# A change to a kernel

A Trainium2 kernel in raw Bass. Each change is traced through the code before it is run; then its result is given, and at the end why.

## The inputs

From the reference program:

~~~python
D_MODEL = 1024
BATCH = 1
SEQ = 2048
DEPTH = 1
PL_DIM = 256
MIX_WIDTH = D_MODEL
DIFF_WIDTH = MIX_WIDTH // 2
RWKV_WIDTH = MIX_WIDTH - DIFF_WIDTH
DIFF_HEAD_DIM = 64
DIFF_HEADS = DIFF_WIDTH // (2 * DIFF_HEAD_DIM)
RWKV_HEAD = 64
RWKV_HEADS = RWKV_WIDTH // RWKV_HEAD
D_DECAY_LORA = 64
D_AAA_LORA = 64
D_GATE_LORA = 160
IN_COLS = 3 * DIFF_WIDTH + 3 * RWKV_WIDTH
ROPE_THETA = 10000.0
Q_BLOCK = 128
NORM_EPS = 1e-6
SUBLN_EPS = 1e-5
GN_EPS = 64e-5
N_GROUPS = 4
EXPERTS_PER_GROUP = 8
N_EXPERTS = N_GROUPS * EXPERTS_PER_GROUP
TOP_K = 2
D_EXPERT = 512
MOE_BLOCK = 128
MAX_POS_OFFSET = 1024
kernel_name = "hymba_diffattn_rwkv7_hmoe_block"
~~~

The reference program's inputs, by name, type and shape:

~~~text
x: float32 [1, 2048, 1024]
p: float32 [1, 1, 2048, 256]
positions: int32 [1, 2048]
attn_norm_g: float32 [1, 1024]
w_in: float32 [1, 1024, 3072]
q_norm_g: float32 [1, 64]
k_norm_g: float32 [1, 64]
lambda_q1: float32 [1, 64]
lambda_k1: float32 [1, 64]
lambda_q2: float32 [1, 64]
lambda_k2: float32 [1, 64]
diff_out_g: float32 [1, 128]
mu_rkv: float32 [1, 3, 512]
mu_wag: float32 [1, 3, 1024]
w0: float32 [1, 512]
w_lora_a: float32 [1, 1024, 64]
w_lora_b: float32 [1, 64, 512]
a0: float32 [1, 512]
a_lora_a: float32 [1, 1024, 64]
a_lora_b: float32 [1, 64, 512]
g_lora_a: float32 [1, 1024, 160]
g_lora_b: float32 [1, 160, 512]
k_k: float32 [1, 512]
k_a: float32 [1, 512]
r_k: float32 [1, 8, 64]
gn_w: float32 [1, 512]
gn_b: float32 [1, 512]
w_out: float32 [1, 1024, 1024]
moe_norm_g: float32 [1, 1024]
w_group: float32 [1, 1024, 4]
w_expert_router: float32 [1, 4, 1024, 8]
w_gate: float32 [1, 32, 1024, 512]
w_up: float32 [1, 32, 1024, 512]
w_down: float32 [1, 32, 512, 1024]
w_pl: float32 [1, 256, 1024]
pl_norm_g: float32 [1, 1024]
pl_gate_norm_g: float32 [1, 1024]
w_pl_gate: float32 [1, 1024, 1024]
~~~

## The kernel

This version passes the check below. Parts that the changes do not touch are left out, as marked.

~~~python
import math
from contextlib import ExitStack, nullcontext
import numpy as np
import concourse.bass as bass
from concourse import mybir
F32 = mybir.dt.float32
I32 = mybir.dt.int32
BF16 = mybir.dt.bfloat16
U32 = mybir.dt.uint32
ALU = mybir.AluOpType
ACT = mybir.ActivationFunctionType
AX = mybir.AxisListType
P = 128
SEQ, D = 2048, 1024
TILES = SEQ // P
KD = D // P
QKV = 1536
RW = 512
# ... lines 19 to 21 left out
DH = 64
# ... lines 23 to 25 left out
BANK = 512
# ... lines 27 to 33 left out
def phase_project(nc, t, ident):
# ... lines 35 to 47 left out
    Z = {key: n for n, key in enumerate(order)}
    NAMES = (("zr",), ("q", "k"), ("v",), ("zk", "zv"))
    BANKS = 4
    def by_scalar(key):
        return key[0] in ("g", "q") or (key[0] == "v" and key[1] % 2 == 0)
    ACT_EV = {key: n + 1 for n, key in enumerate(k for k in order if by_scalar(k))}
    DVE_EV = {key: n + 1 for n, key in enumerate(k for k in order if not by_scalar(k))}
# ... lines 55 to 59 left out
    with ExitStack() as ctx:
        sb = lambda n, s, d=F32: ctx.enter_context(nc.sbuf_tensor(n, s, d))
        sems = []
        def sem(name):
            sems.append(t["semctx"].enter_context(nc.semaphore(name)))
            return sems[-1]
# ... lines 66 to 139 left out
        def _(sp):
# ... lines 141 to 157 left out
            def store(key):
                n, (name, i) = STAGED[key], key
                rows = slice(i * P, (i + 1) * P)
                if name == "v":
                    dst = t["v"][rows, :]
                elif name[0:2] in MIXED:
                    c = MIXED.index(name[0:2])
                    now = t["zn"] if name in MIXED else t["zr"][1:SEQ + 1, :]
                    dst = now[rows, c * BANK:(c + 1) * BANK]
                else:
                    dst = t["lo"][("w", "a", "g").index(name), rows, :]
# ... lines 169 to 271 left out
        def _(act):
# ... lines 273 to 301 left out
            def evac(key):
                act.wait_ge(z_done, Z[key] + 1)
                wait_free_stage(act, key)
                n = STAGED[key]
                nc.scalar.copy(stage[n % Z_STAGES][:], pZ[:, Z[key] % BANKS, :]).then_inc(ev_act, 1)
                act.wait_ge(ev_act, ACT_EV[key])
                act.sem_inc(staged[n % Z_STAGES], 1)
# ... lines 309 to 385 left out
        def _(dve):
# ... lines 387 to 405 left out
            def evac(key):
                n = STAGED[key]
                dve.wait_ge(z_done, Z[key] + 1)
                wait_free_stage(dve, key)
                bank = pZ[:, Z[key] % BANKS, :]
                if key[0] in ("w", "a"):
                    nc.vector.tensor_tensor(stage[n % Z_STAGES][:], bank, bias[:, ("w", "a").index(key[0]), :], ALU.add).then_inc(ev_dve, 1)
                else:
                    nc.vector.tensor_copy(stage[n % Z_STAGES][:], bank).then_inc(ev_dve, 1)
                    dve.wait_ge(ev_dve, DVE_EV[key])
                    dve.sem_inc(staged[n % Z_STAGES], 1)
            def evac_mixed(name, i):
                now, past = STAGED[(name, i)], STAGED[(name + "_past", i)]
                bank = pZ[:, Z[(name, i)] % BANKS, :]
# ... lines 420 to 547 left out
        def _(pe):
# ... lines 549 to 563 left out
            def chunk(p, i, name, c):
                m = p * TILES + i
                bank = free_bank((name, i))
# ... lines 567 to 657 left out
WIDE = BANK + BANK // 2
def phase_attention(nc, t, ident, ahead, spent=()):
# ... lines 660 to 681 left out
    with ExitStack() as ctx:
        sb = lambda n, s, d=F32: ctx.enter_context(nc.sbuf_tensor(n, s, d))
        sems = []
        def sem(name):
            sems.append(t["semctx"].enter_context(nc.semaphore(name)))
            return sems[-1]
# ... lines 688 to 712 left out
        o_out = [sem(f"B_out{s}") for s in range(2)]
# ... lines 714 to 716 left out
        def scores_of(n, w):
            step = BANK if w <= BANK else WIDE
            return pS[n % 2][:, 0:2 * step].rearrange("p (m k) -> p m k", m=2)[:, :, 0:w]
        @block.sync
        def _(sp):
# ... lines 722 to 736 left out
            def load_ahead(i, n):
                name, src = (("sig", t["lo"][0]), ("a", t["lo"][1]), ("z", t["zn"]), ("rkv", t["zr"]))[n]
                sp.dma_start(ahead[name][i][:], src[i * P:(i + 1) * P, :]).then_inc(ahead["z_in"][i], 16)
            def load_params():
                for name in ("k_k", "k_a", "r_k"):
                    src = t[name].rearrange("h n -> (h n)") if name == "r_k" else t[name]
                    sp.dma_start(ahead[name][:], src.partition_broadcast(P)).then_inc(par_in, 16)
            for g in range(G):
                sp.wait_ge(o_done, g + 1)
                sp.dma_start(t["mix"][ROW[g] * P:(ROW[g] + 1) * P, HEAD[g] * P:(HEAD[g] + 1) * P], o_st[g % 2][:]).then_inc(o_out[g % 2], 16)
                if G // 2 <= g < G // 2 + 8:
                    load_ahead((g - G // 2) // 4, g % 4)
# ... lines 749 to 755 stand in the diff
                sp.wait_ge(o_out[s], 16 * (G // 2))
        @block.gpsimd
        def _(pool):
# ... lines 759 to 762 left out
            pool.affine_select(out=mask[:], in_=mask[:], compare_op=ALU.is_ge, fill=MASKED, base=0,
                               pattern=[[-1, P]], channel_multiplier=1).then_inc(consts, 1)
# ... lines 765 to 771 stand in the diff
                pool.wait_ge(par_in, 16 * 8)
                pool.drain()
                pool.tensor_tensor(ahead["kk0"][:], rkv[:, RW:2 * RW], ahead["k_k"][:], ALU.mult)
            pool.wait_ge(gained, 1)
            for g in range(G):
# ... lines 777 to 781 left out
                if g >= 2:
                    pool.wait_ge(o_out[g % 2], (g // 2) * 16)
# ... lines 784 to 909 left out
        def _(pe):
            pe.wait_ge(half, 1)
            def scores(n):
# ... lines 913 to 930 left out
                else:
                    mid = WIDE - BANK
                    tail = product(0, BANK, w, not diag)
                    if diag:
                        tail = add(0, mask_h)
# ... lines 936 to 975 left out
HV = 8
CK = 64
DECAY = math.exp(-0.5)
GN_EPS = 64e-5
LEVELS = (1, 2, 4, 8, 16, 32)
class Events:
    def __init__(self, sem, names):
        self.sem, self.at = sem, {n: k + 1 for k, n in enumerate(names)}
        assert len(self.at) == len(names)
        self.n, self.seen = len(names), 0
    def value(self, name, step):
        return self.nth(self.at[name], step)
    def nth(self, k, step):
        return step * self.n + (self.n + k)
    def in_order(self, name):
# ... lines 991 to 1016 stand in the diff
        same = [other for other in names if bank_of(other) == bank_of(name)]
        if same:
            return same[-1], back
def ahead_inputs(nc, ctx, top):
    sem = lambda n: ctx.enter_context(nc.semaphore(n))
    at = [top + k * KD * BANK * 4 for k in range(2)]
    view = lambda n, cols, k, first: nc.alloc_sbuf_tensor_at(f"{n}{k}", [P, cols], F32, offset=at[k] + first * 4)
# ... lines 1024 to 1030 stand in the diff
    mix_at = nc.sbuf_top
    for n, name in enumerate(("k_k", "k_a", "r_k", "kk0")):
        ahead[name] = nc.alloc_sbuf_tensor_at(f"c_{name}", [P, RW], F32, offset=mix_at + n * RW * 4)
# ... lines 1034 to 1036 left out
def make_masks(pool, ahead, made):
    cst, maskG, maskC, i64, ind, bits = (ahead[n] for n in ("cst", "maskG", "maskC", "i64", "ind", "bits"))
# ... lines 1039 to 1075 left out
def phase_rwkv(nc, t, ident, ahead, spent=()):
    with ExitStack() as ctx:
        sb = lambda n, s, d=F32: ctx.enter_context(nc.sbuf_tensor(n, s, d))
        sem = lambda n: t["semctx"].enter_context(nc.semaphore(n))
        two = lambda n, s, d=F32: [sb(f"{n}{k}", s, d) for k in range(2)]
        z, rkv, sig, a = (ahead[n] for n in ("z", "rkv", "sig", "a")); g = two("c_g", [P, RW])
# ... lines 1082 to 1088 stand in the diff
        cT = two("c_cT", [P, 4, 4, P])
        pc = two("c_pc", [P, 2, 4])
        Bh = [b[:, 0:HV, :].rearrange("p h d -> p (h d)") for b in BA]; AR1 = [b[:, HV:3 * HV, :].rearrange("p (h k) n -> p h k n", k=2) for b in BA]; AR2 = two("c_AR2", [P, HV, 2, CK])
        T = two("c_T", [P, HV, CK])
        TT = two("c_TT", [P, HV, CK]); TP = sb("c_TP", [P, 4, 2, CK]); X = sb("c_X", [P, 2, 4, CK]); IX = sb("c_one_plus_X", [P, 2, 4, CK])
        WU = sb("c_WU", [P, HV, 2, DH]); RpT = sb("c_RpT", [P, 4, P]); Y0 = sb("c_Y0", [P, RW])
# ... lines 1095 to 1103 stand in the diff
        block = ctx.enter_context(nc.Block())
        def bank(name):
            return ps[:, bank_of(name), :]
# ... lines 1107 to 1109 left out
        def steps(eng, body):
            body(-1, 1, {"prep"}, None)
            body(0, 0, {"main", "prep"}, None)
            with eng.Fori(0, (TILES - 2) // 2) as j:
                body(j * 2 + 1, 1, {"main", "tail", "prep"}, j)
                body(j * 2 + 2, 0, {"main", "tail", "prep"}, j)
            body(TILES - 1, 1, {"main", "tail"}, None)
            body(TILES, 0, {"tail"}, None)
        def nth(tile, j, ahead):
            return tile // 2 if isinstance(tile, int) else j + ahead
        def group(name):
            return "tail" if name in TAIL else "prep" if name in PREP else "main"
        def heads(ap):
            return ap.rearrange("p (h d) -> p h d", d=DH)
        @block.sync
        def _(sp):
            for dst, name in ((gn_w, "gn_w"), (gn_b, "gn_b")):
                sp.dma_start(dst[:], t[name].partition_broadcast(P)).then_inc(par, 16)
            def after(e, name, i):
                sp.wait_ge(e.sem, e.value(name, i))
            def load_w_out(h, k, kd):
                p, rows = slice(k * QUARTER, (k + 1) * QUARTER), kd * P + k * QUARTER
                sp.dma_start(ahead["w_out"][h][p, kd, :], t["w_out"][rows:rows + QUARTER, h * BANK:(h + 1) * BANK]).then_inc(ahead["s_w"][h], 16)
            def load_third(i, k, c, dst, name):
# ... lines 1134 to 1140 stand in the diff
                p = slice(k * QUARTER, (k + 1) * QUARTER)
                sp.dma_start(dst[i % 2][p, :], t["lo"][c, i * P + k * QUARTER:i * P + (k + 1) * QUARTER, :]).then_inc(z_in[i % 2], 16)
            def load_g(i, k):
                p = slice(k * P // 2, (k + 1) * P // 2)
                sp.dma_start(g[i % 2][p, :], t["lo"][2, i * P + k * P // 2:i * P + (k + 1) * P // 2, :]).then_inc(g_in[i % 2], 16)
            def store(i, k):
                p = slice(k * P // 2, (k + 1) * P // 2)
                sp.dma_start(t["mix"][(i - 1) * P + k * P // 2:(i - 1) * P + (k + 1) * P // 2, RW:2 * RW], yo[p, :]).then_inc(o_out, 16)
            def store_ends(i):
                after(AC, "P", i - 1)
                sp.dma_start(t["ends"][i], Pt[CK - 1:P:CK, :]).then_inc(ends_out, 16)
            def load_ends(i):
                sp.wait_ge(ends_out, 16 * (i + 1))
                with nc.allow_non_contiguous_dma(reason="4 KB of chunk decays, turned onto the partitions"):
                    sp.dma_start(pc[i % 2][:].rearrange("p c a -> p (c a)"), t["ends"][i].rearrange("c (a p) -> p (c a)", p=P)).then_inc(pc_in[i % 2], 16)
# ... lines 1156 to 1161 left out
            for i in range(TILES):
# ... lines 1163 to 1168 left out
                for k, job in enumerate(("X1a", "X1b", "Wa", "TX1a")):
                    after(PE, job, i)
                    load_third(i + 2, k, 1, z, "zn")
                for k, job in enumerate(("TX1b", "Wb", "Tr1", "X2a")):
# ... lines 1173 to 1207 stand in the diff
            for s in range(2):
                sp.dma_start(ahead["mix"][s][:], t["mix"][s * P:(s + 1) * P, :]).then_inc(ahead["mix_in"][s], 16)
            for i in (TILES - 1, TILES):
# ... lines 1211 to 1215 left out
            sp.wait_ge(o_out, 32 * (TILES + 1))
        @block.gpsimd
        def _(pool):
# ... lines 1219 to 1230 stand in the diff
                        PO.in_order(name)
                        pool.drain().then_inc(PO.sem, 1)
                def mul(out, x0, x1, op=ALU.mult):
                    return lambda: pool.tensor_tensor(out, x0, x1, op)
                real = "prep" in what
# ... lines 1236 to 1255 stand in the diff
                ev("rk", mul(rk[:], rk[:], r_k[:]))
                if real:
                    pool.wait_ge(DV.sem, DV.value("ssk", i))
                ev("rsk", mul(rsk[:], ssk[:], cst[:, 2, :], ALU.pow))
                if real:
                    pool.wait_ge(PE.sem, PE.value("X5b", i - 1)) if not (isinstance(i, int) and i < 0) else None
# ... lines 1262 to 1279 stand in the diff
                    pool.wait_ge(g_in[n], nth(i - 1, j, 0) * 32 + 32)
                    pool.wait_ge(o_out, i * 32)
                    pool.tensor_tensor(yo[:], y[:], gn_w[:], ALU.mult)
# ... lines 1283 to 1285 left out
                    pool.tensor_tensor(yo[:], yo[:], bv[n][:], ALU.add)
                    pool.drain()
                if real:
# ... lines 1289 to 1295 stand in the diff
                n = 1 - s
                def ev(name, make, *waits):
                    if group(name) in what:
                        for e, other in waits:
                            act.wait_ge(e.sem, e.value(other, i))
                        AC.in_order(name)
                        make().then_inc(AC.sem, 1)
                    else:
                        AC.in_order(name)
                        act.drain().then_inc(AC.sem, 1)
                def evac(name, out, src=None, waits=()):
                    b = bank(name)
                    ev(name, lambda: nc.scalar.copy(out, src(b) if src else b), (PE, name), *waits)
# ... lines 1309 to 1312 left out
                def tr(level):
                    evac(f"Tr{level}", TP[:].rearrange("p j c n -> p (j c n)"))
                def w_(f):
                    evac(f"W{f}", WU[:, half(f), :, :].rearrange("p h a d -> p h (a d)"), four)
                def x_(level, f):
                    evac(f"X{level}{f}", X[:, AB.index(f), :, :], narrow)
                def t_(p):
# ... lines 1320 to 1331 stand in the diff
                    act.wait_ge(DV.sem, DV.value("Bh", i - 1)) if not (isinstance(i, int) and i < 0) else None
                    if not (isinstance(i, int) and i < 0):
                        act.wait_ge(ends_out, i * 16 + 16)
                        act.sem_inc(passed, 1)
# ... lines 1336 to 1362 stand in the diff
            dve.wait_ge(cs_p, 1)
            def step(i, s, what, j):
                n = 1 - s
                started = not (isinstance(i, int) and i < 0)
                def ev(name, make, *waits):
                    if group(name) in what:
                        for e, other in waits:
                            dve.wait_ge(e.sem, e.value(other, i))
                        if name[:2] in ("G3", "TX", "X5"):
                            dve.sem_inc(passed, 1)
                        DV.in_order(name)
                        make().then_inc(DV.sem, 1)
                    else:
                        DV.in_order(name)
                        dve.drain().then_inc(DV.sem, 1)
                def fill_T(name, level, f):
                    def make():
# ... lines 1380 to 1383 left out
                def add_to_one(f):
                    def make():
# ... lines 1386 to 1394 left out
                if "main" in what:
                    dve.wait_ge(PO.sem, PO.value("T_init", i - 1))
                if "tail" in what:
                    dve.wait_ge(pc_in[n], nth(i - 1, j, 0) * 16 + 16)
# ... lines 1399 to 1404 stand in the diff
                        return nc.vector.tensor_tensor(dst[:], St[:], pc[n][:, c, :].unsqueeze(2).broadcast_to([P, 4, DH]), ALU.mult)
                    ev(f"S{c}", make, (PE, f"S{c}"))
                for f in AB:
                    fill_T(f"G3{f}", 0, f)
                for f in AB:
                    masked(f"G1{f}", AR1, f)
                for f in AB:
                    masked(f"G2{f}", AR2, f)
# ... lines 1413 to 1455 stand in the diff
                    return nc.vector.tensor_scalar(s1[:], s1[:], 1.0 / DH, None, ALU.mult)
                ev("s1", mean)
                dve.drain()
# ... lines 1459 to 1465 stand in the diff
        def _(pe):
            def step(i, s, what, j):
                n = 1 - s
                first = isinstance(i, int) and i < 0
                def ready(names, waits):
# ... lines 1471 to 1475 left out
                    for e in (AC, DV, PO):
                        at_ = [(-back, e.at[other]) for who, other, back in asked if who is e]
                        if at_:
                            back, n_ = max(at_)
                            pe.wait_ge(e.sem, e.nth(n_, i + back))
# ... lines 1481 to 1487 left out
                def job(name, make, *waits):
                    if not skipped(name):
                        ready((name,), waits)
                        PE.in_order(name)
                        make(bank(name)).then_inc(PE.sem, 1)
                def two_jobs(names, make, *waits):
                    if skipped(names[0]):
                        skipped(names[1])
                        return
                    ready(names, waits)
                    for n_ in range(8):
                        for k, name in enumerate(names):
                            last = make(bank(name), k, n_)
                            if n_ == 7:
                                PE.in_order(name)
                                last.then_inc(PE.sem, 1)
                def each(name, hs, mm, *waits):
                    def make(b):
                        for h in hs:
                            last = mm(b, h)
                        return last
                    job(name, make, *waits)
                def chunked(name, hs, mm, *waits):
                    def make(b):
                        for h in hs:
                            for r in CHUNKS:
                                last = mm(b[r], h, r)
                        return last
                    job(name, make, *waits)
                def cols(b, h, w):
                    return b[:, h * w:(h + 1) * w]
                def at(h):
# ... lines 1520 to 1528 stand in the diff
                        last = nc.tensor.matmul(b[r, (h // 2) * CK:(h // 2 + 1) * CK], cT[s][at(h), h // 2, 0, r], cT[s][at(h), h // 2, 2, r], start=True, stop=True)
                    return last
                def g12(name, kind):
                    def make(b, k, n_):
# ... lines 1533 to 1535 left out
                def tr(level):
                    def make(b):
                        for p in range(4):
                            last = nc.tensor.transpose(b[:, p * P:(p + 1) * P], T[s][:, 2 * p:2 * p + 2, :].rearrange("p h n -> p (h n)"), ident[:])
                        return last
                    job(f"Tr{level}", make, (DV, "G3b" if level == 0 else f"TX{level}b", 0))
                def x_(level, f):
                    r = CHUNKS[AB.index(f)]
                    each(f"X{level}{f}", range(HV), lambda b, h: nc.tensor.matmul(cols(b[at(h)], h // 2, CK), AR1[s][r, h, 0, :], T[s][r, h, :], start=True, stop=True),
                         (DV, "G1b" if level == 1 else f"TX{level - 1}b", 0))
                def tx(level, f):
                    def make(b):
                        for h in hs_of(f):
                            for c, r in enumerate(CHUNKS):
                                pair = (TP[at(h), h // 2, c, :], X[at(h), c, h // 2, :]) if level < 5 else (IX[at(h), c, h // 2, :], TP[at(h), h // 2, c, :])
                                last = nc.tensor.matmul(cols(b[r], h // 2, CK), *pair, start=True, stop=True)
                        return last
# ... lines 1553 to 1559 stand in the diff
                def nn(b, c, h):
                    r, out, hc = CHUNKS[c], b[at(h), (h // 2) * DH:(h // 2 + 1) * DH], slice(h * DH, h * DH + DH)
                    nc.tensor.matmul(out, Bh[n][r, hc], WU[r, h, 1, :], start=True, stop=False)
                    return nc.tensor.matmul(out, Kh[n][r, hc], V[n][r, hc], start=False, stop=True)
                def y0(b, h):
                    for r in CHUNKS:
                        nc.tensor.matmul(cols(b[r], h, DH), AR1[n][r, h, 1, :], WU[r, h, 1, :], start=True, stop=False)
                    for r in CHUNKS:
                        last = nc.tensor.matmul(cols(b[r], h, DH), AR2[n][r, h, 1, :], V[n][r, h * DH:(h + 1) * DH], start=False, stop=True)
# ... lines 1569 to 1575 stand in the diff
                def d_(b, h, r):
                    return nc.tensor.matmul(cols(b, h, DH), AR2[s][r, h, 0, :], V[s][r, h * DH:(h + 1) * DH], start=True, stop=True)
                def t_(p):
                    def make(b):
# ... lines 1580 to 1586 stand in the diff
                def level(l):
                    tr(l - 1); x_(l, "a"); x_(l, "b")
                def filled(l):
# ... lines 1590 to 1600 stand in the diff
            for i in range(1, TILES - 1):
                step(i, i % 2, {"main", "tail", "prep"}, None)
# ... lines 1603 to 1640 left out
def matmul_split(nc, out, lhsT, rhs, steps, start=True, stop=True):
# ... lines 1642 to 1663 left out
def phase_out(nc, t, ident, logits, emb, ahead):
    with ExitStack() as ctx:
        sb = lambda n, s, d=F32: ctx.enter_context(nc.sbuf_tensor(n, s, d))
        sem = lambda n: t["semctx"].enter_context(nc.semaphore(n))
# ... lines 1668 to 1676 left out
        s_w = ahead["s_w"]; w_high = sem("D_w_high"); w_low = sem("D_w_low"); s_par = sem("D_params")
        mix_in = ahead["mix_in"]; x_in = [sem(f"D_x_in{s}") for s in range(2)]
# ... lines 1679 to 1681 left out
        passed = t["passed"]
        block = ctx.enter_context(nc.Block())
        @block.sync
        def _(sp):
# ... lines 1686 to 1697 left out
            def step(i, s):
# ... lines 1699 to 1721 left out
        def _(pool):
            pool.memset(zeros[:], 0.0).then_inc(zeroed, 1)
            rsqrt = Rsqrt(pool, sb, "d_rsqrt", sem("D_rsqrt"))
            def step(i, s):
                pool.wait_ge(ss_done, i + 1)
                pool.sem_inc(passed, 1)
                rsqrt(rstd[:, s:s + 1], ss[:, s:s + 1], i, rstd_done)
            first_pairs_last(pool, TILES, step)
        @block.scalar
        def _(act):
# ... lines 1732 to 1743 left out
            def step(i, s):
# ... lines 1745 to 1759 left out
        def _(dve):
# ... lines 1761 to 1776 left out
            def step(i, s):
# ... lines 1778 to 1803 left out
        def _(pe):
# ... lines 1805 to 1825 left out
            def step(i, s):
# ... lines 1827 to 1861 left out
        sb = lambda n, s, d=F32: ctx.enter_context(nc.sbuf_tensor(n, s, d))
        sem = lambda n: t["semctx"].enter_context(nc.semaphore(n))
# ... lines 1864 to 1871 left out
        before = sb("r_before", [P, P]); ones = sb("r_ones", [P, P])
# ... lines 1873 to 2153 left out
def phase_experts(nc, t, ident, ids, tab, ends, order, wgu, wd, gu_in, up_in, dn_in, w_plg, fin, emb, rows_of, y_out):
    with ExitStack() as ctx:
        sb = lambda n, s, d=F32: ctx.enter_context(nc.sbuf_tensor(n, s, d))
        sem = lambda n: t["semctx"].enter_context(nc.semaphore(n))
# ... lines 2158 to 2168 left out
        passed = passed_sp = t["passed"]; gu_ready = sem("E_gate_ready"); up_ready = sem("E_up_ready"); dn_ready = sem("E_down_ready")
# ... lines 2170 to 2209 left out
        def steps(eng, body, tail):
            last = eng.value_load(ends[0:1, EXPERTS - 1:EXPERTS], min_val=BLOCKS // 2 + 1, max_val=BLOCKS)
            for i in range(BLOCKS // 2):
                body(i)
            with eng.Fori(BLOCKS // 4, BLOCKS // 2) as j:
                for s in range(2):
                    with eng.If(last > j * 2 + (s + 1)):
                        body(j * 2 + s)
            tail(eng.value_load(ends[0:1, 3 * EXPERTS:3 * EXPERTS + 1], min_val=BLOCKS // 2 - 1, max_val=BLOCKS - 2))
        @block.gpsimd
        def _(pool):
# ... lines 2221 to 2239 left out
            def tail(i):
# ... lines 2241 to 2246 left out
        def _(act):
# ... lines 2248 to 2307 left out
            def tail(i):
# ... lines 2309 to 2411 left out
    sb = lambda n, s: t["semctx"].enter_context(nc.sbuf_tensor(n, s, F32))
    sem = lambda n: t["semctx"].enter_context(nc.semaphore(n))
# ... lines 2414 to 2421 left out
        sb = lambda n, s, d=F32: ctx.enter_context(nc.sbuf_tensor(n, s, d))
        sem = lambda n: t["semctx"].enter_context(nc.semaphore(n))
# ... lines 2424 to 2691 left out
def block_kernel(nc, a):
    with ExitStack() as ctx:
        sb = lambda n, s, d=F32: ctx.enter_context(nc.sbuf_tensor(n, s, d))
# ... lines 2695 to 2734 left out
        with ExitStack() as moe:
            with shared:
# ... lines 2737 to 2739 left out
                rows_of = {"idx": moe.enter_context(nc.sbuf_tensor("e_idx", [P, 1], U32)), "x": moe.enter_context(nc.sbuf_tensor("e_x", [P, D], F32)),
                           "idx_ready": ctx.enter_context(nc.semaphore("E_idx")), "x_in": ctx.enter_context(nc.semaphore("E_x_in"))}
# ... lines 2742 to 2763 left out
~~~

## The check

Each version is built for the chip and then run in the instruction-level simulator with its race detector on. The run must end, and the outputs must be finite and agree with the reference within bounds. A version can fail by a data race, a semaphore race, a deadlock, NaN or inf, wrong values, a read of memory that it has not written, or a refusal by the build. The simulator fills memory that was never written with NaN and refuses most reads of bytes that still belong to an earlier tile.

## Change 1, to the kernel above

~~~diff
--- before.py
+++ after.py
@@ -749,7 +749,7 @@
                 if g == G // 2 + 8:
                     load_params()
                     for i in range(2):
-                        sp.sem_inc(ahead["z_in"][i], 512 - 4 * 16)
+                        sp.sem_inc(ahead["z_in"][i], Z_IN - 4 * 16)
             for s in spent:
                 sp.sem_clear(s)
             for s in range(2):
@@ -765,7 +765,7 @@
             make_masks(pool, ahead, consts)
             def first_sums():
                 z, rkv = ahead["z"][0], ahead["rkv"][0]
-                pool.wait_ge(ahead["z_in"][0], 512)
+                pool.wait_ge(ahead["z_in"][0], Z_IN)
                 for c in (1, 0, 2):
                     cols = slice(c * RW, (c + 1) * RW)
                     pool.tensor_tensor(rkv[:, cols], rkv[:, cols], z[:, cols], ALU.add)
@@ -991,26 +991,30 @@
         assert self.at[name] == self.seen % self.n + 1, (name, self.seen % self.n)
         self.seen += 1
 AB = "ab"
-PE_JOBS = ["cum", "G3a", "G3b", "G1a", "G1b", "G2a", "G2b",
+PE_JOBS = ["G3a", "G3b", "G1a", "G1b", "G2a", "G2b",
            "Tr0", "X1a", "X1b", "Wa", "TX1a", "TX1b", "Wb",
-           "Tr1", "X2a", "X2b", "MR0", "MR1", "NN0", "NN1", "TX2a", "TX2b",
-           "Tr2", "X3a", "X3b", "S0", "TX3a", "TX3b", "Y0", "S1", "Ya", "Yb",
-           "Tr3", "X4a", "X4b", "TX4a", "TX4b", "T0",
-           "Tr4", "X5a", "X5b", "T1", "D", "TX5a", "TX5b", "T2", "T3"]
+           "Tr1", "X2a", "X2b", "MR0", "MR1", "TX2a", "TX2b", "NN0", "NN1", "cum",
+           "Tr2", "X3a", "X3b", "S0", "TX3a", "TX3b", "Y0", "S1",
+           "Tr3", "X4a", "X4b", "Ya", "Yb", "TX4a", "TX4b", "D",
+           "Tr4", "X5a", "X5b", "T0", "T1", "T2", "T3", "TX5a", "TX5b"]
 PREP_JOBS = ("cum", "T0", "T1", "T2", "T3")
 TAIL = ("Wa", "Wb", "MR0", "MR1", "NN0", "NN1", "Y0", "S0", "S1", "Ya", "Yb", "sqy", "s1", "yc", "s2", "yn", "ysum", "rsy", "out")
 PREP = PREP_JOBS + ("P", "cumsb", "Pex", "sqk", "vcopy", "kp", "ssk", "kkn", "Ah", "Bh", "bon", "T_init", "rkv", "kk0", "rsk", "ex", "b", "Kh", "Rh", "rk", "bv")
-ACT_EV = ["Tr0", "X1a", "X1b", "Wa", "Wb", "Tr1", "P", "cumsb", "X2a", "X2b", "sqk", "Tr2", "X3a", "X3b", "Y0", "Pex",
-          "Tr3", "X4a", "X4b", "Tr4", "sqy", "T0", "T1", "TX5a", "TX5b", "T2", "T3", "vcopy", "D"]
-DVE_EV = ["G3a", "G3b", "G1a", "G1b", "G2a", "G2b", "TX1a", "TX1b", "kp", "MR0", "MR1", "TX2a", "TX2b", "NN0", "NN1", "ssk", "S0", "TX3a", "TX3b",
-          "bon", "kkn", "S1", "Ya", "Yb", "Bh", "Ah", "TX4a", "TX4b", "s1", "yc", "X5a", "X5b", "s2", "yn"]
-POOL_EV = ["kk0", "ex", "rkv", "Rh", "rk", "rsk", "T_init", "b", "Kh", "rsy", "bv", "out"]
+ACT_EV = ["sqk", "Tr0", "X1a", "X1b", "Wa", "Wb", "Tr1", "X2a", "X2b", "NN0", "NN1", "Tr2", "X3a", "X3b", "P", "cumsb", "Y0", "Pex", "vcopy",
+          "Tr3", "X4a", "X4b", "D", "Tr4", "sqy", "T0", "T1", "T2", "T3", "TX5a", "TX5b"]
+DVE_EV = ["G3a", "G3b", "G1a", "G1b", "G2a", "G2b", "TX1a", "TX1b", "kp", "MR0", "TX2a", "TX2b", "MR1", "ssk", "S0", "TX3a", "TX3b",
+          "bon", "S1", "kkn", "Ah", "Ya", "Yb", "TX4a", "TX4b", "Bh", "s1", "yc", "X5a", "X5b", "s2", "yn"]
+POOL_EV = ["rkv", "rk", "rsk", "T_init", "ex", "Rh", "b", "Kh", "kk0", "rsy", "bv", "out"]
 MAIN_JOBS = [n for n in PE_JOBS if n not in PREP_JOBS]
+RING_JOBS = [n for n in MAIN_JOBS if n != "Tr4"]
 BANKS = 6
 QUARTER = P // 4
+Z_IN, ZK_IN = 24 * 16, 8 * 16
 CHUNKS = (slice(0, CK), slice(CK, 2 * CK))
 def bank_of(name):
-    return MAIN_JOBS.index(name) % BANKS if name in MAIN_JOBS else BANKS + PREP_JOBS.index(name) % 2
+    if name == "Tr4":
+        return bank_of("TX4a")
+    return RING_JOBS.index(name) % BANKS if name in RING_JOBS else BANKS + PREP_JOBS.index(name) % 2
 def before_in_bank(name):
     k = PE_JOBS.index(name)
     for back, names in ((0, PE_JOBS[:k]), (1, PE_JOBS[k:])):
@@ -1024,7 +1028,7 @@
     return {"at": at, "z": [view("c_z", 3 * RW, k, 0) for k in range(2)], "rkv": [view("c_rkv", 3 * RW, k, 3 * RW) for k in range(2)],
             "sig": [view("c_sig", RW, k, 6 * RW) for k in range(2)], "a": [view("c_a", RW, k, 7 * RW) for k in range(2)],
             "w_out": [nc.alloc_sbuf_tensor_at(f"d_w_out{k}", [P, KD, BANK], F32, offset=at[k]) for k in range(2)],
-            "z_in": [sem(f"C_z_in{k}") for k in range(2)], "s_w": [sem(f"D_w_out{h}") for h in range(2)], "mix_in": [sem(f"D_mix_in{s}") for s in range(2)]}
+            "z_in": [sem(f"C_z_in{k}") for k in range(2)], "zk_in": [sem(f"C_zk_in{k}") for k in range(2)], "s_w": [sem(f"D_w_out{h}") for h in range(2)], "mix_in": [sem(f"D_mix_in{s}") for s in range(2)]}
 def ahead_masks(nc, mixes, masks, ahead):
     right = lambda n, shape, d=F32: masks.enter_context(nc.sbuf_tensor(n, shape, d, side="right"))
     ahead["mix"] = [mixes.enter_context(nc.sbuf_tensor(f"d_mix{s}", [P, D], F32, side="right")) for s in range(2)]
@@ -1082,7 +1086,7 @@
         k_k, k_a, r_k, kk0, cst, maskG, maskC, i64, ind, lv = (ahead[n] for n in ("k_k", "k_a", "r_k", "kk0", "cst", "maskG", "maskC", "i64", "ind", "lv"))
         gn_w = sb("c_gnw", [P, RW]); gn_b = sb("c_gnb", [P, RW])
         Pt = sb("c_P", [P, RW]); iP = sb("c_invP", [P, RW]); cumsb = sb("c_cum", [P, RW]); Pex = sb("c_Pex", [P, RW])
-        sq = sb("c_sq", [P, RW]); kp = sb("c_kp", [P, RW]); kkn = sb("c_kkn", [P, RW]); bb = sb("c_b", [P, RW])
+        sq = sb("c_sq", [P, RW]); sqk = sb("c_sqk", [P, RW]); kp = sb("c_kp", [P, RW]); kkn = sb("c_kkn", [P, RW]); bb = sb("c_b", [P, RW])
         rk = sb("c_rkp", [P, RW]); bon = sb("c_bon", [P, HV]); ssk = sb("c_ssk", [P, HV]); rsk = sb("c_rsk", [P, HV])
         AD = two("c_AD", [P, 2, HV, DH])
         BA = two("c_BA", [P, 3 * HV, DH]); Kh = two("c_Kh", [P, RW]); Rh = sb("c_Rh", [P, RW]); V = two("c_V", [P, RW]); bv = two("c_bv", [P, RW])
@@ -1095,9 +1099,8 @@
         MT = sb("c_MT", [P, 2, 4, DH]); NN = sb("c_NN", [P, 2, 4, DH]); St = sb("c_Stmp", [P, 4, DH])
         S = [two(f"c_S{k}", [P, 4, DH]) for k in range(2)]
         y = sb("c_y", [P, RW]); s1 = sb("c_s1", [P, HV]); s2 = sb("c_s2", [P, HV]); rsy = sb("c_rsy", [P, HV]); yo = sb("c_yo", [P, RW])
-        tiny = sb("c_tiny", [P, HV])
         ps = ctx.enter_context(nc.psum_tensor("p_ring", [P, 8, BANK], F32))
-        z_in = ahead["z_in"]; g_in = [sem(f"C_g_in{k}") for k in range(2)]; par = sem("C_params"); pc_in = [sem(f"C_pc_in{k}") for k in range(2)]; ends_out = sem("C_ends_out"); o_out = sem("C_out")
+        z_in = ahead["z_in"]; zk_in = ahead["zk_in"]; g_in = [sem(f"C_g_in{k}") for k in range(2)]; par = sem("C_params"); pc_in = [sem(f"C_pc_in{k}") for k in range(2)]; ends_out = sem("C_ends_out"); o_out = sem("C_out")
         cs_p = sem("C_zero_state"); passed = t["passed"] = sem("passed")
         PE = Events(sem("C_pe"), PE_JOBS); AC = Events(sem("C_act"), ACT_EV)
         DV = Events(sem("C_dve"), DVE_EV); PO = Events(sem("C_pool"), POOL_EV)
@@ -1134,7 +1137,7 @@
                 if i >= TILES:
                     return load_w_out(i - TILES, k, c + (0 if name == "zn" else 3))
                 p, cols = slice(k * QUARTER, (k + 1) * QUARTER), slice(c * RW, (c + 1) * RW)
-                sp.dma_start(dst[i % 2][p, cols], t[name][i * P + k * QUARTER:i * P + (k + 1) * QUARTER, cols]).then_inc(z_in[i % 2], 16)
+                sp.dma_start(dst[i % 2][p, cols], t[name][i * P + k * QUARTER:i * P + (k + 1) * QUARTER, cols]).then_inc((zk_in if c == 1 else z_in)[i % 2], 16)
             def load_lora(i, k, c, dst):
                 if i >= TILES:
                     return load_w_out(i - TILES, k, 6 + c)
@@ -1173,35 +1176,35 @@
                     after(PE, job, i)
                     load_third(i + 2, k, 1, rkv, "zr")
                 after(PO, "Kh", i - 1)
-                for k, job in enumerate(("X2b", "MR1", "NN1", "TX2b")):
+                for k, job in enumerate(("X2b", "MR1", "TX2b", "NN1")):
                     after(PE, job, i)
                     load_lora(i + 2, k, 1, a)
-                if i + 1 < TILES:
-                    store_ends(i + 1)
                 for k, job in enumerate(("Tr2", "X3a", "X3b", "S0")):
                     after(PE, job, i)
                     load_third(i + 2, k, 0, z, "zn")
+                if i + 1 < TILES:
+                    store_ends(i + 1)
                 for k, job in enumerate(("TX3a", "TX3b", "Y0", "S1")):
                     after(PE, job, i)
                     load_third(i + 2, k, 0, rkv, "zr")
                 if i >= 2:
                     after(PO, "out", i - 1)
-                    for k, job in enumerate(("Ya", "Yb")):
+                    for k, job in enumerate(("Tr3", "X4a")):
                         after(PE, job, i)
                         store(i - 1, k)
-                    for k, job in enumerate(("Tr3", "X4a")):
+                    for k, job in enumerate(("X4b", "Ya")):
                         after(PE, job, i)
                         load_g(i, k)
                 after(DV, "S1", i)
                 if i + 1 < TILES:
                     load_ends(i + 1)
-                for k, job in enumerate(("X4b", "TX4a", "TX4b", "T0")):
+                for k, job in enumerate(("Yb", "TX4a", "TX4b", "D")):
                     after(PE, job, i)
                     load_third(i + 2, k, 2, z, "zn")
                 after(PO, "bv", i - 1)
                 after(DV, "bon", i - 1)
                 after(AC, "vcopy", i - 1)
-                for k, job in enumerate(("Tr4", "X5a", "X5b", "T1")):
+                for k, job in enumerate(("Tr4", "X5a", "X5b", "T0")):
                     after(PE, job, i)
                     load_third(i + 2, k, 2, rkv, "zr")
             sp.wait_ge(o_out, 32 * (TILES - 1))
@@ -1219,12 +1222,11 @@
             for k in range(2):
                 pool.memset(S[k][0][:], 0.0)
             pool.tensor_copy(IX[:].rearrange("p c h n -> p (c h) n"), i64[:].unsqueeze(1).broadcast_to([P, HV, CK]))
-            pool.tensor_copy(tiny[:], cst[:, 0, :])
             pool.drain().then_inc(cs_p, 1)
             def step(i, s, what, j):
                 n = 1 - s
                 def ev(name, make):
-                    if group(name) in what:
+                    if ("next" if name == "kk0" else group(name)) in what:
                         PO.in_order(name)
                         make().then_inc(PO.sem, 1)
                     else:
@@ -1236,20 +1238,12 @@
                 added = isinstance(i, int) and i < 0
                 r_, k_, v_ = (slice(c * RW, (c + 1) * RW) for c in range(3))
                 if real:
-                    pool.wait_ge(z_in[n], nth(i + 1, j, 1) * 512 + 512)
-                if real and not added:
-                    pool.tensor_tensor(rkv[n][:, k_], rkv[n][:, k_], z[n][:, k_], ALU.add)
-                    pool.drain()
-                ev("kk0", pool.drain if added else mul(kk0[:], rkv[n][:, k_], k_k[:]))
+                    pool.wait_ge(z_in[n], nth(i + 1, j, 1) * Z_IN + Z_IN)
                 if real and not added:
                     pool.tensor_tensor(rkv[n][:, r_], rkv[n][:, r_], z[n][:, r_], ALU.add)
+                ev("rkv", pool.drain if added else mul(rkv[n][:, v_], rkv[n][:, v_], z[n][:, v_], ALU.add))
                 if real:
-                    pool.wait_ge(AC.sem, AC.value("cumsb", i))
-                ev("ex", mul(cumsb[:], cumsb[:], sig[n][:], ALU.subtract))
-                ev("rkv", pool.drain if added else mul(rkv[n][:, v_], rkv[n][:, v_], z[n][:, v_], ALU.add))
-                pool.drain()
-                ev("Rh", mul(Rh[:], rkv[n][:, r_], Pt[:]))
-                if real:
+                    pool.drain()
                     pool.wait_ge(DV.sem, DV.value("kp", i))
                     pool.tensor_tensor(rk[:], rkv[n][:, r_], kp[:], ALU.mult)
                     pool.drain()
@@ -1262,18 +1256,26 @@
                     pool.sem_inc(passed, 1)
                 ev("T_init", lambda: pool.tensor_copy(T[n][:], i64[:].unsqueeze(1).broadcast_to([P, HV, CK])))
                 if real:
+                    pool.wait_ge(AC.sem, AC.value("cumsb", i))
+                ev("ex", mul(cumsb[:], cumsb[:], sig[n][:], ALU.subtract))
+                ev("Rh", mul(Rh[:], rkv[n][:, r_], Pt[:]))
+                if real:
                     pool.wait_ge(DV.sem, DV.value("kkn", i))
                 ev("b", mul(bb[:], kkn[:], a[n][:]))
                 if real:
                     pool.wait_ge(PE.sem, PE.value("NN1", i))
                 ev("Kh", mul(Kh[n][:], kp[:], iP[:]))
+                if "next" in what:
+                    if isinstance(i, int) and i < 0:
+                        pool.wait_ge(z_in[s], Z_IN)
+                    else:
+                        pool.wait_ge(zk_in[s], nth(i + 2, j, 2 - s) * ZK_IN)
+                    pool.tensor_tensor(rkv[s][:, k_], rkv[s][:, k_], z[s][:, k_], ALU.add)
+                    pool.drain()
+                ev("kk0", mul(kk0[:], rkv[s][:, k_], k_k[:]))
                 if "tail" in what:
                     pool.wait_ge(DV.sem, DV.value("s2", i))
-                    pool.tensor_tensor(tiny[:], s2[:], cst[:, 0, :], ALU.mult)
-                    pool.drain()
-                    pool.tensor_tensor(tiny[:], tiny[:], cst[:, 1, :], ALU.add)
-                    pool.drain()
-                ev("rsy", mul(rsy[:], tiny[:], cst[:, 2, :], ALU.pow))
+                ev("rsy", mul(rsy[:], s2[:], cst[:, 2, :], ALU.pow))
                 if "tail" in what:
                     pool.wait_ge(par, 16 * 2)
                     pool.wait_ge(DV.sem, DV.value("yn", i))
@@ -1289,7 +1291,15 @@
                     pool.wait_ge(DV.sem, DV.value("bon", i))
                 ev("bv", lambda: pool.tensor_tensor(heads(bv[n][:]), heads(rkv[n][:, 2 * RW:3 * RW]), bon[:].unsqueeze(2).broadcast_to([P, HV, DH]), ALU.mult))
                 ev("out", mul(yo[:], yo[:], g[n][:]))
-            steps(pool, step)
+            step(-1, 1, {"prep", "next"}, None)
+            step(0, 0, {"main", "prep", "next"}, None)
+            with pool.Fori(0, (TILES - 4) // 2) as j:
+                step(j * 2 + 1, 1, {"main", "tail", "prep", "next"}, j)
+                step(j * 2 + 2, 0, {"main", "tail", "prep", "next"}, j)
+            step(TILES - 3, 1, {"main", "tail", "prep", "next"}, None)
+            step(TILES - 2, 0, {"main", "tail", "prep"}, None)
+            step(TILES - 1, 1, {"main", "tail"}, None)
+            step(TILES, 0, {"tail"}, None)
         @block.scalar
         def _(act):
             def step(i, s, what, j):
@@ -1320,12 +1330,24 @@
                     evac(f"T{p}", cT[n][:, p, :, :], lambda b: b.rearrange("p (k n) -> p k n", k=4), ((DV, "MR1"),))
                 def turned(f):
                     evac(f"TX5{f}", TT[s][:, half(f), :], narrow)
+                def narrow_copy(c):
+                    evac(f"NN{c}", NN[:, c, :, :], lambda b: b[:, 0:4 * DH].rearrange("p (a d) -> p a d", d=DH))
+                if "prep" in what and not (isinstance(i, int) and i < 0):
+                    act.wait_ge(PO.sem, PO.value("kk0", i - 1))
+                ev("sqk", lambda: nc.scalar.activation(sqk[:], kk0[:], ACT.Square))
                 tr(0)
                 x_(1, "a")
                 x_(1, "b")
                 w_("a")
                 w_("b")
                 tr(1)
+                x_(2, "a")
+                x_(2, "b")
+                narrow_copy(0)
+                narrow_copy(1)
+                tr(2)
+                x_(3, "a")
+                x_(3, "b")
                 if "prep" in what:
                     act.wait_ge(PE.sem, PE.value("cum", i))
                     act.wait_ge(PO.sem, PO.value("Kh", i - 1)) if not (isinstance(i, int) and i < 0) else None
@@ -1336,27 +1358,21 @@
                     nc.scalar.activation(Pt[:], bank("cum"), ACT.Exp, scale=-DECAY)
                 ev("P", lambda: nc.scalar.activation(iP[:], bank("cum"), ACT.Exp, scale=DECAY))
                 ev("cumsb", lambda: nc.scalar.copy(cumsb[:], bank("cum")))
-                x_(2, "a")
-                x_(2, "b")
-                ev("sqk", lambda: nc.scalar.activation(sq[:], kk0[:], ACT.Square), (PO, "kk0"))
-                tr(2)
-                x_(3, "a")
-                x_(3, "b")
                 evac("Y0", Y0[:])
                 ev("Pex", lambda: nc.scalar.activation(Pex[:], cumsb[:], ACT.Exp, scale=-DECAY), (PO, "ex"))
+                ev("vcopy", lambda: nc.scalar.copy(V[n][:], rkv[n][:, 2 * RW:3 * RW]), (PO, "rkv"), (PE, "Y0"))
                 tr(3)
                 x_(4, "a")
                 x_(4, "b")
+                evac("D", AD[s][:, 1, :, :], heads)
                 tr(4)
                 ev("sqy", lambda: nc.scalar.activation(sq[:], y[:], ACT.Square), (DV, "yc"))
                 t_(0)
                 t_(1)
+                t_(2)
+                t_(3)
                 turned("a")
                 turned("b")
-                t_(2)
-                t_(3)
-                ev("vcopy", lambda: nc.scalar.copy(V[n][:], rkv[n][:, 2 * RW:3 * RW]), (PO, "rkv"), (PE, "Y0"))
-                evac("D", AD[s][:, 1, :, :], heads)
             steps(act, step)
         @block.vector
         def _(dve):
@@ -1399,6 +1415,7 @@
                     dve.sem_inc(passed, 1)
                 def state(c):
                     def make():
+                        dve.wait_ge(AC.sem, AC.value(f"NN{c}", i))
                         nc.vector.tensor_tensor(St[:], bank(f"S{c}")[:, 0:4 * DH].rearrange("p (a d) -> p a d", d=DH), NN[:, c, :, :], ALU.add)
                         dve.drain()
                         dst = S[n][1] if c == 0 else S[s][0]
@@ -1413,43 +1430,45 @@
                 for f in AB:
                     fill_T(f"TX1{f}", 1, f)
                 if "prep" in what:
-                    dve.wait_ge(PO.sem, PO.value("kk0", i))
-                    dve.wait_ge(z_in[n], nth(i + 1, j, 1) * 512 + 512)
+                    dve.wait_ge(z_in[n], nth(i + 1, j, 1) * Z_IN + Z_IN)
+                    if started:
+                        dve.wait_ge(PO.sem, PO.value("kk0", i - 1))
+                    dve.sem_inc(passed, 1)
                     nc.vector.scalar_tensor_tensor(kp[:], a[n][:], -1.0, k_a[:], ALU.add, ALU.mult)
                     dve.drain()
                 ev("kp", lambda: nc.vector.scalar_tensor_tensor(kp[:], kp[:], 1.0, rkv[n][:, RW:2 * RW], ALU.add, ALU.mult))
-                for c, r in enumerate(CHUNKS):
+                def turned_products(c):
                     def mr():
-                        b = bank(f"MR{c}").rearrange("p (a k d) -> p a k d", k=2, d=DH)
+                        r, b = CHUNKS[c], bank(f"MR{c}").rearrange("p (a k d) -> p a k d", k=2, d=DH)
                         nc.vector.tensor_tensor(MT[:, c, :, :], b[:, :, 0, :], i64[:].unsqueeze(1).broadcast_to([P, 4, DH]), ALU.add)
                         return nc.vector.tensor_tensor(RpT[:, :, r], b[:, :, 1, :], cT[n][:, :, 1, r], ALU.add)
                     ev(f"MR{c}", mr, (PE, f"MR{c}"))
+                turned_products(0)
                 for f in AB:
                     fill_T(f"TX2{f}", 2, f)
-                for c in range(2):
-                    ev(f"NN{c}", lambda: nc.vector.tensor_copy(NN[:, c, :, :], bank(f"NN{c}")[:, 0:4 * DH].rearrange("p (a d) -> p a d", d=DH)), (PE, f"NN{c}"))
+                turned_products(1)
                 if "prep" in what:
                     dve.wait_ge(AC.sem, AC.value("sqk", i))
-                    nc.vector.tensor_reduce(ssk[:], heads(sq[:]), AX.X, ALU.add)
+                    nc.vector.tensor_reduce(ssk[:], heads(sqk[:]), AX.X, ALU.add)
                     dve.drain()
                 ev("ssk", lambda: nc.vector.tensor_scalar(ssk[:], ssk[:], 1e-24, None, ALU.max))
                 state(0)
                 for f in AB:
                     fill_T(f"TX3{f}", 3, f)
                 ev("bon", lambda: nc.vector.tensor_reduce(bon[:], heads(rk[:]), AX.X, ALU.add), (PO, "rk"))
+                state(1)
                 ev("kkn", lambda: nc.vector.tensor_tensor(heads(kkn[:]), heads(kk0[:]), rsk[:].unsqueeze(2).broadcast_to([P, HV, DH]), ALU.mult),
                    (PO, "rsk"))
-                state(1)
+                dve.drain()
+                ev("Ah", lambda: nc.vector.scalar_tensor_tensor(AD[n][:, 0, :, :], heads(kkn[:]), -1.0, heads(Pex[:]), ALU.mult, ALU.mult), (AC, "Pex"), (PE, "Wb"))
                 if "tail" in what:
                     dve.wait_ge(PO.sem, PO.value("out", i - 1))
                 for f in AB:
                     ev(f"Y{f}", lambda: nc.vector.tensor_tensor(heads(y[:])[:, half(f), :], bank(f"Y{f}")[:, 0:4 * DH].rearrange("p (h n) -> p h n", h=4),
                                                                 heads(Y0[:])[:, half(f), :], ALU.add), (PE, f"Y{f}"), (AC, "Y0"))
-                ev("Bh", lambda: nc.vector.tensor_tensor(Bh[n][:], bb[:], iP[:], ALU.mult), (PO, "b"), (PE, "NN1"))
-                ev("Ah", lambda: nc.vector.scalar_tensor_tensor(AD[n][:, 0, :, :], heads(kkn[:]), -1.0, heads(Pex[:]), ALU.mult, ALU.mult), (AC, "Pex"), (PE, "Wb"))
                 for f in AB:
                     fill_T(f"TX4{f}", 4, f)
-                dve.drain()
+                ev("Bh", lambda: nc.vector.tensor_tensor(Bh[n][:], bb[:], iP[:], ALU.mult), (PO, "b"), (PE, "NN1"))
                 def mean():
                     nc.vector.tensor_reduce(s1[:], heads(y[:]), AX.X, ALU.add)
                     dve.drain()
@@ -1459,7 +1478,11 @@
                 ev("yc", lambda: nc.vector.tensor_tensor(heads(y[:]), heads(y[:]), s1[:].unsqueeze(2).broadcast_to([P, HV, DH]), ALU.subtract))
                 for f in AB:
                     add_to_one(f)
-                ev("s2", lambda: nc.vector.tensor_reduce(s2[:], heads(sq[:]), AX.X, ALU.add), (AC, "sqy"))
+                if "tail" in what:
+                    dve.wait_ge(AC.sem, AC.value("sqy", i))
+                    nc.vector.tensor_reduce(s2[:], heads(sq[:]), AX.X, ALU.add)
+                    dve.drain()
+                ev("s2", lambda: nc.vector.tensor_scalar(s2[:], s2[:], 1.0 / DH, GN_EPS, ALU.mult, ALU.add))
                 ev("yn", lambda: nc.vector.tensor_tensor(heads(y[:]), heads(y[:]), rsy[:].unsqueeze(2).broadcast_to([P, HV, DH]), ALU.mult), (PO, "rsy"))
             steps(dve, step)
         @block.tensor
@@ -1520,9 +1543,6 @@
                     return slice(DH * (h % 2), DH * (h % 2) + DH)
                 def cum(b):
                     return nc.tensor.matmul(b, maskG[:, 1, :], sig[n][:], start=True, stop=True)
-                if "prep" in what:
-                    pe.wait_ge(z_in[n], nth(i + 1, j, 1) * 512 + 512)
-                job("cum", cum)
                 def g3(b, h):
                     for c in range(2):
                         r = slice(c * CK, c * CK + CK)
@@ -1553,7 +1573,7 @@
                     job(f"TX{level}{f}", make, (AC if level < 5 else DV, f"X{level}b", 0), (AC, f"Tr{level - 1}", 0))
                 def w_(f):
                     chunked(f"W{f}", hs_of(f), lambda b, h, r: nc.tensor.matmul(cols(b, h // 2, P), TT[n][r, h, :], AD[n][r, :, h, :], start=True, stop=True),
-                            (AC, "D", 1))
+                            (AC, "D", 1), (AC, "TX5b", 1))
                 def mr(b, c, h):
                     r, col = CHUNKS[c], (h // 2) * 2 * DH
                     return nc.tensor.matmul(b[at(h), col:col + 2 * DH], WU[r, h, 0, :], BA[n][r, h:2 * h + 10:h + 9, :], start=True, stop=True)
@@ -1569,7 +1589,7 @@
                     return last
                 def s_(c):
                     each(f"S{c}", range(HV), lambda b, h: nc.tensor.matmul(b[at(h), (h // 2) * DH:(h // 2 + 1) * DH], MT[at(h), c, h // 2, :], S[n][c][at(h), h // 2, :], start=True, stop=True),
-                         (DV, f"NN{c}", 0), *(((DV, "S0", 0),) if c else ((DV, "S1", 1),)))
+                         (DV, f"MR{c}", 0), *(((DV, "S0", 0),) if c else ((DV, "S1", 1),)))
                 def y_(b, k, n_):
                     j, c, rows = n_ // 2, n_ % 2, slice(DH * k, DH * k + DH)
                     return nc.tensor.matmul(cols(b[CHUNKS[c]], j, DH), RpT[rows, j, CHUNKS[c]], S[n][c][rows, j, :], start=True, stop=True)
@@ -1580,7 +1600,7 @@
                         for k, src in enumerate((AD[n][:, 0, 2 * p:2 * p + 2, :].rearrange("p h d -> p (h d)"), Rh[:, p * P:(p + 1) * P], Bh[n][:, p * P:(p + 1) * P], Kh[n][:, p * P:(p + 1) * P])):
                             last = nc.tensor.transpose(b[:, k * P:(k + 1) * P], src, ident[:])
                         return last
-                    job(f"T{p}", make, (DV, "Ah", 0), (PO, "Kh", 0))
+                    job(f"T{p}", make, (DV, "Ah", 0), (DV, "Bh", 0), (PO, "Kh", 0))
                 each("G3a", hs_of("a"), g3, (AC, "T3", 1))
                 each("G3b", hs_of("b"), g3)
                 g12("G1", 2)
@@ -1590,11 +1610,14 @@
                     tx(l, "a"); tx(l, "b")
                 g12("G2", 3)
                 level(1); w_("a"); filled(1); w_("b")
-                level(2); two_jobs(("MR0", "MR1"), mr, (AC, "Wb", 0)); two_jobs(("NN0", "NN1"), nn); filled(2)
-                level(3); s_(0); filled(3)
-                each("Y0", range(HV), y0); s_(1); two_jobs(("Ya", "Yb"), y_, (DV, "MR1", 0), (DV, "S0", 0))
-                level(4); filled(4); t_(0)
-                level(5); t_(1); chunked("D", range(HV), d_, (DV, "G2b", 0), (AC, "vcopy", 1)); filled(5); t_(2); t_(3)
+                level(2); two_jobs(("MR0", "MR1"), mr, (AC, "Wb", 0)); filled(2); two_jobs(("NN0", "NN1"), nn)
+                if "prep" in what:
+                    pe.wait_ge(z_in[n], nth(i + 1, j, 1) * Z_IN + Z_IN)
+                job("cum", cum)
+                level(3); s_(0); filled(3); each("Y0", range(HV), y0); s_(1)
+                level(4); two_jobs(("Ya", "Yb"), y_, (DV, "MR1", 0), (DV, "S0", 0)); filled(4)
+                chunked("D", range(HV), d_, (DV, "G2b", 0), (AC, "vcopy", 1))
+                level(5); t_(0); t_(1); t_(2); t_(3); filled(5)
             step(-1, 1, {"prep"}, None)
             pe.wait_ge(cs_p, 1)
             step(0, 0, {"main", "prep"}, None)
~~~

### Trace

1. Hunks in order.
 - Attention SP and Pool: constant 512 becomes `Z_IN` = 24*16 = 384 on `z_in`.
 - Lists: new orders for PE, ACT, DVE and Pool events; `NN0/NN1` and the early `sqk` on ACT; `RING_JOBS`, with `Tr4` sharing `TX4a`'s bank; `ZK_IN` = 128.
 - `ahead_inputs`: two semaphores `zk_in`.
 - Buffers: new `sqk` [P,512] F32, `tiny` removed.
 - SP: column third 1 counts on `zk_in`; job gates and `store_ends` move.
 - Pool: the k sum and `kk0` move to the end of a step, for tile i+2; variance scaling leaves; the step loop is written out.
 - ACT: `sqk` first, `P`/`cumsb` after `X3b`, NN copies, `vcopy` and `D` earlier, T0 to T3 before TX5.
 - DVE: waits on ACT's NN, `MR1` after TX2, `Ah` before `Ya`, `Bh` after TX4, one `dve.drain()` leaves the place before `mean`, `s2` is scaled here.
 - PE: `cum` moves after NN; W waits also on `TX5b`; S waits on MR; T waits also on `Bh`.

2. Counts. A tile has 6 thirds of 4 quarters plus 2 lora of 4 quarters, 32 DMAs. Third 1 takes 8 of them (128) and leaves 24 (384). For tiles 0 and 1, four loads give 64 and the `sem_inc` gives 320, together 384. `z_in` counts agree.

3. `zk_in` values. Step -1 (s=1) sums tile 1 and waits `z_in[1]` >= 384. Step 0 sums tile 2: `nth(2)`=1, 128 on slot 0. Loop j=0: i=1 wants tile 3, (0+1)*128; i=2 wants tile 4, (0+2)*128, after tiles 2 and 4. At j=5, i=12 wants tile 14: 7*128, tiles 2 to 14. Step 13 wants tile 15: 7*128. Step 14 has no "next", and `kk0` becomes a drain. The counts close. The next batch for a slot starts after PE `X1a`(i+2), which waits DVE `G1b`(i+2), after `kp`(i+1), after PO `kk0`(i): no increment overtakes the wait.

4. Do event orders match the traces? PE: G3, G1, G2, Tr0, X1, Wa, TX1, Wb, Tr1, X2, MR, TX2, NN, cum, Tr2, X3, S0, TX3, Y0, S1, Tr3, X4, Y, TX4, D, Tr4, X5, T0 to T3, TX5. This equals `PE_JOBS`. The ACT, DVE and Pool bodies likewise follow their lists (Pool: rkv, rk, rsk, T_init, ex, Rh, b, Kh, kk0, rsy, bv, out). The `in_order` assertion holds.

5. Banks. `RING_JOBS` has 42 names, 42 % 6 = 0. TX4a is 35, bank 5; Tr4 takes 5; TX5b is 41, bank 5. `before_in_bank` picks the last earlier name in a bank: Tr4 follows TX4a, TX5b follows Tr4. Tr4 waits DVE `TX4b`, later than `TX4a`'s evacuation. NN0/NN1 are in banks 2/3 after X2a/X2b, Ya/Yb in 3/4 after TX3b/Y0. The lines of `ready` that turn this into waits are partly left out; names are found in `e.at`, so moving NN to ACT is followed as far as the print shows.

6. Is there a cycle? DVE `Ah` waits ACT `Pex`, after `Y0`, after PE `Y0`, which needs nothing after `Ah`. `Pex` waits PO `ex`, which needs `cumsb`, `ssk` and PE `X5b`(i-1). `ssk` needs `sqk`, first on ACT. ACT `sqy` waits `yc`, after `Bh`, after PO `b`, after `kkn`. T0 needs `Bh` and `Kh`; `Kh` needs NN1. SP's `store_ends(i+1)` needs `P` of step i only. Pool's wait for tile i+2 needs SP loads gated on early PE jobs of step i. No cycle is visible.

7. kk0 and kp. Pool overwrites `kk0` in step i after `kkn`(i), which implies `rsk`, `ssk` and `sqk`. ACT `sqk`(i+1) waits `kk0`(i), which also releases `sqk`'s buffer, since `ssk`(i) precedes `kkn`(i). `kp`(i+1) is overwritten after PO `kk0`(i), later than `Kh`(i). Step -1 reads `kk0` from attention's `first_sums`; that rests on the phase boundary, which also protects the immediate Pool `memset` of `S`. Nothing shows a fault.

8. Other new reads. `NN` is written by ACT and read in `state` after `dve.wait_ge(AC.sem, AC.value(f"NN{c}", i))`. `MT` and `RpT` are waited by S and Y. `V[n]` is replaced after PE `Y0`, its last tail reader. `Rh` reads `Pt` after the `cumsb` wait. `s2`'s reduce is drained before its `tensor_scalar`, whose 1/DH and GN_EPS stand in for the two `tiny` operations. The old constants in `cst` are set in lines left out.

9. Removed drain, on DVE. The old order was `Ya`, `Yb`, `Bh`, `Ah`, TX4a, TX4b, `dve.drain()`, then `mean`. The new drain sits between `kkn` and `Ah`, where it covers `kkn`. What now lies between
 `ev(f"Y{f}", ... heads(y[:])[:, half(f), :] ...)`
 and
 `nc.vector.tensor_reduce(s1[:], heads(y[:]), AX.X, ALU.add)`?
 TX4a, TX4b and `Bh`. The drain inside `mean` follows the reduce, so it comes too late for this read.

10. Does some wait order it through another engine? DVE TX4a/TX4b wait PE's TX4 jobs. PE's waits there: ACT `X4b` and `Tr3`, and bank 5's earlier user `S1`, which is DVE event 19 against `Yb` at 23; bank 0's is `Tr3` on ACT. None reaches `Yb`. ACT up to `X4b` waits PE `Y0`, PO `ex` and PO `rkv`, none past `Yb`. `Bh` waits PO `b`, which waits DVE `kkn` (event 20), and PE `NN1`. The first PE wait that reaches a Y event is X5b, bank 3 after `Ya`, and DVE meets it only after `yc`. So no semaphore chain leads from `Yb` to the reduce.

11. Could same-engine order be enough? The Trainium skill's Vector page states that the per-op DRAIN does not make a same-engine read-after-write safe. It also measured that one intervening DVE op removed the stale read. Silicon would therefore likely return right data here, with three ops between, but that is a timing observation and not an ordering edge for a race detector. The body of `fill_T` is partly left out (lines 1380 to 1383); a drain inside it would close the gap, and none is printed. The old code drained here although it also had TX4 in between.

12. Other same-engine pairs: `kkn` to `Ah` has the moved drain; `ssk`, `kp`, `s1` and `s2` have theirs; `yc` to `yn` goes through `rsy`; Pool's k sum is drained before `kk0`, and its r and v sums before `rk`. Only `y` is uncovered.

13. Weighing: counts, orders, banks and cycles close. The one open place is `y` written by `Ya`/`Yb` and reduced into `s1` with neither drain nor wait. It first arises in step 1, the first with "tail", and does not depend on data. The forecast is a data race on `c_y` in SBUF; the doubts are the hidden `fill_T` lines and how strictly the detector treats one engine's queue.

Verdict before the run: it fails with a data race (chance of passing: 30 in 100).

### Result

The version failed with a data race.

~~~text
RaceCondition: Single-core race (core 0)
READ(c_y) without proper synchronization with prior op WRITE(c_y) which is DVE instruction #1329, but this READ is only synchronized with DVE instructions through #1327.
Prior Instruction I-15091 : DVE TensorTensor wait:S[C_act]>=R[DVE_tmp_15088] out=[dt.float32@c_y_set:[[512, 128], [128, 4], [1, 64]]] in=[dt.float32@p_ring_set+1536:[[4096, 128], [1, 256]], dt.float32@c_Y0_set:[[512, 128], [128, 4], [1, 64]]] op=AluOpType.add  update:S[C_dve]++1
Current Instruction I-15114 : DVE TensorReduce out=[dt.float32@c_s1_set:[[8, 128], [1, 8]]] in=[dt.float32@c_y_set:[[512, 128], [64, 8], [1, 64]]] op=AluOpType.add axis=AxisListType.X 
~~~

## Trying a fix

Step 9 found this fault. The prior write #1329 is `Ya`: its input at `p_ring_set+1536` is bank 3 and its output four heads of `c_y`. The read is `tensor_reduce` in `mean`, synchronized only through #1327. `Yb`, written later, needs the same cover; the first reduce needs a drain immediately before it.

~~~diff
--- before.py
+++ after.py
@@ -1470,4 +1470,5 @@
                     fill_T(f"TX4{f}", 4, f)
                 ev("Bh", lambda: nc.vector.tensor_tensor(Bh[n][:], bb[:], iP[:], ALU.mult), (PO, "b"), (PE, "NN1"))
+                dve.drain()
                 def mean():
                     nc.vector.tensor_reduce(s1[:], heads(y[:]), AX.X, ALU.add)
~~~

The restored drain follows `Ya`, `Yb`, both TX4 fills and `Bh`, and precedes the reduce, so both halves of `y` are complete before it reads. The drain between `kkn` and `Ah` stays. No event is added and no semaphore count or buffer changes; a drain waits on DVE's own work, so no cycle arises. The remaining risk is a second fault in the reordered prep and tail work, which the first stop could have hidden. Chance of passing: 80 in 100.

The patched version passed the check.

The run confirms that the drain closes the race and that no further fault stopped this version; it was not run on a chip. The patch cures the fault. The cause says a drain "immediately before it"; the true need is a drain, or a wait that covers `Yb`'s event, after `Yb` and before the reduce, so a drain right after the Y loop would do. No run tested the change's other hunks alone.

## Why change 1 failed

The deciding rule comes from the message and the Trainium skill's Vector page: program order on DVE does not make a read-after-write safe. Before the change, the drain after TX4 stood between both Y writes and the reduce. That page also measured that one intervening DVE op removes the stale read. Three events' ops intervene after `Yb`, so a chip would likely read correctly even without the drain; this was not run.

The trace in hindsight. The forecast was right, and step 9 decided it; step 10 closed the indirect routes. One claim in step 10 is false: "The first PE wait that reaches a Y event is X5b". `Tr4` waits `(DV, "TX4b", 0)`, event 25, past `Yb` at 23, and `X5a` waits it too. The conclusion stands, because DVE waits for no such PE job before the reduce. Step 13 left open the unprinted lines of `fill_T` and the detector's strictness within one queue. The message settles both: nothing there synchronised the write, and program order did not count. Step 5 rested partly on left-out lines of `ready`, steps 7 and 8 on an unprinted phase boundary and `cst`. The patched version differs from the failing one only by this drain.

To carry over. When a change moves or removes a `drain()` while reordering one Vector queue, list every write before its old place and check that each later same-engine reader still has a drain or a semaphore chain after that write.
